# A change to a kernel

A Trainium2 kernel in raw Bass. Each change is traced through the code before it is run; then its result is given, and at the end why.

## The inputs

From the reference program:

~~~python
D_MODEL = 1024
BATCH = 1
SEQ = 512
DEPTH = 2
GLA_HEADS = 4
GLA_DK = 64
GLA_DV = 128
GLA_GATE_RANK = 16
GLA_GATE_TEMP = 16.0
GLA_CHUNK = 64
NSA_HEADS = 8
NSA_KV_GROUPS = 2
NSA_HPG = NSA_HEADS // NSA_KV_GROUPS
NSA_DH = 64
NSA_CMP_BLOCK = 32
NSA_CMP_STRIDE = 16
NSA_CMP_HIDDEN = 128
NSA_SEL_BLOCK = 64
NSA_TOPN = 16
NSA_WINDOW = 512
NSA_QBLOCK = 128
NSA_BRANCHES = 3
SGU_WIDTH = 2 * D_MODEL
SGU_GROUPS = 8
SGU_CHUNK = 128
FFN_HIDDEN = 4 * D_MODEL
NORM_EPS = 1e-6
NEG_BIG = -1e30
POS_BIG = 1e30
EVEN_PROJ_SIZES = (GLA_HEADS * GLA_DK, GLA_HEADS * GLA_DK, GLA_HEADS * GLA_DV, GLA_GATE_RANK, GLA_HEADS * GLA_DV, NSA_HEADS * NSA_DH, NSA_KV_GROUPS * NSA_DH, NSA_KV_GROUPS * NSA_DH, NSA_KV_GROUPS * NSA_DH, NSA_KV_GROUPS * NSA_DH, NSA_KV_GROUPS * NSA_DH, NSA_KV_GROUPS * NSA_DH, NSA_HEADS * NSA_BRANCHES)
EVEN_PROJ_WIDTH = sum(EVEN_PROJ_SIZES)
EVEN_MIX_WIDTH = GLA_HEADS * GLA_DV + NSA_HEADS * NSA_DH
DEPTH_2 = 1
HEAD_DIM = 64
N_HEADS_B = 4
def setup_inputs(seed=0):
    out = dict(first_inputs(seed))
    for name, value in second_inputs(seed + 1).items():
        if name != "x":
            out[name + "_2"] = value
    return out
def setup_inputs(seed=0):
    import zlib
    import numpy as np
    out = dict(_drawn_inputs(seed))
    spreads = {}
    factors = {'nsa_gate_b': 4.701,
     'o_ln_g': 3.8,
     'o_ln_b': 8.0,
     'b_ada_2': 6.216,
     'norm_mix_2': 8.0,
     'norm_ffn_2': 8.0,
     'norm_final_2': 2.781}
    for name, (base, spread) in spreads.items():
        noise = np.random.default_rng([zlib.crc32(name.encode()), seed]).standard_normal(out[name].shape)
        drawn = base * np.exp(spread * noise) if base else spread * noise
        out[name] = jnp.asarray(drawn.astype(out[name].dtype))
    for name, factor in factors.items():
        out[name] = (out[name] * factor).astype(out[name].dtype)
    return out
~~~

## The kernel

This version passes the check below. Parts that the changes do not touch are left out, as marked.

~~~python
from contextlib import ExitStack
import numpy as np
import concourse.bass as bass
from concourse import mybir
F32 = mybir.dt.float32
F32R = mybir.dt.float32r
I32 = mybir.dt.int32
ALU = mybir.AluOpType
ACT = mybir.ActivationFunctionType
AX = mybir.AxisListType
P = 128
SEQ, D = 512, 1024
# ... lines 13 to 34 left out
    def link(self, instruction):
        instruction.then_inc(self.semaphore, 1)
        self.n = self.n + 1
        self.engine.wait_ge(self.semaphore, self.n)
    def enter(self, it, links):
        self.base, self.links = self.n, links
# ... lines 41 to 44 left out
    def __init__(self, first, count, unit, done, per):
        self.first, self.count, self.unit, self.done, self.per = first, count, unit, done, per
E_IN = ("small", "gq", "gk", "gv0", "kc", "gv1", "nq0", "nq1", "ks_kw", "vs_vw", "gr0", "gr1")
def plan():
    order = [("e_in", len(E_IN), 2), ("e_out", 4, 0),
             ("f0_up0", 6, 2), ("f0_down0", 6, 0), ("f0_up1", 6, 2), ("f0_down1", 6, 0),
             ("f0_up2", 4, 2), ("f0_down2", 4, 0),
             ("o_u0", 2, 2), ("o_v", 8, 2), ("o_u", 6, 2), ("o_out", 8, 0),
             ("f1_up0", 6, 2), ("f1_down0", 6, 0), ("f1_up1", 6, 2), ("f1_down1", 6, 0),
             ("f1_up2", 4, 2), ("f1_down2", 4, 0),
             ("s_qk", 6, 2), ("s_va", 3, 2), ("s_small", 1, 1), ("s_qkb", 2, 2), ("s_vb", 1, 2),
             ("s_gate", 8, 2), ("s_upa", 1, 8), ("s_upb", 1, 8), ("s_out", 4, 0),
             ("g_up0", 12, 2), ("g_down0", 6, 0), ("g_up1", 10, 2), ("g_down1", 5, 0)]
    stages, n, u, done = {}, 0, 0, 0
    for name, count, units in order:
        stages[name] = Stage(n, count, u, done, units or 1)
        n += count
        u += count * units
        done += count * units if units else count + 3
    return stages, n, u
def program(nc, A, out):
    S, N_TILES, N_UNITS = plan()
    TWO_PIECES = tuple(E_IN.index(name) for name in ("small", "ks_kw", "vs_vw"))
    ctx = ExitStack()
    def loaded(n):
        return 16 * (n // 2 + 1) + 16 * sum(t <= n and t % 2 == n % 2 for t in TWO_PIECES)
    def tiles(eng, stage, body):
        pairs = stage.count // 2
        if pairs > 1:
            with eng.Fori(0, pairs) as it:
                body(it * 2, 0, it)
                body(it * 2 + 1, 1, it)
        elif pairs:
            body(0, 0, 0)
            body(1, 1, 0)
        if stage.count % 2:
            body(stage.count - 1, 0, pairs)
    with ctx:
        def sb(name, shape, dt=F32):
            return ctx.enter_context(nc.sbuf_tensor(name, shape, dt))
        KB_ = 256
        arena = [0]
        def place(name, shape, at_kb, dt=F32):
            stack = ExitStack()
            if at_kb:
                arena[0] += 1
                stack.enter_context(nc.sbuf_tensor(f"pad{arena[0]}", [P, int(at_kb * KB_)], F32))
            t = stack.enter_context(nc.sbuf_tensor(name, shape, dt))
            stack.close()
            return t
        h = sb("h", [P, NT, D])
        w_raw = sb("w_raw", [P, 2, TILE])
        w_hi = sb("w_hi", [P, 2, TILE], F32R)
        w_lo = sb("w_lo", [P, 2, TILE], F32R)
        key_parts = place("key_parts", [P, 4, SEQ], 0, F32R)
        g1_row = sb("g1_row", [P, D])
# ... lines 101 to 106 stand in the diff
        col_mod = sb("col_mod", [P, 4, DK])
        small = sb("small", [P, 64])
        ss = sb("ss", [P, 16])
        rstd = sb("rstd", [P, 16])
        root = sb("root", [P, 17])
        neg_half = sb("neg_half", [P, 1])
        att_stat = sb("att_stat", [P, 2, 16])
        chunk_decay = sb("chunk_decay", [P, 2, 8])
        branch_gate = sb("branch_gate", [P, NT, NG_COLS])
        col_gain = cols[:, 0:48].rearrange("p (g k) -> p g k", g=6)
        c_col = cols[:, 48:56]
        b_ada_col = cols[:, 56:104]
        ln_g_col = cols[:, 104:120]
        ln_b_col = cols[:, 120:136]
        b_gate = cols[:, 136:138]
        gla_norm = cols[:, 138:142]
        cmp_pos = cols[:, 142:174].rearrange("p (x a) -> p x a", x=2)
        b_forget = sb("b_forget", [4, 1])
        f_pick = sb("f_pick", [P, 4], F32R)
        key_part_f = place("key_part_f", [P, SEQ], 0, F32R)
        f_row = sb("f_row", [P, SEQ])
        W_, M_, R_, E_, X_, Y_ = 0, 4, 20, 24, 34, 66
        work = place("work", [P, 2, SEQ], W_)
        const_rows = place("const_rows", [P, 3, P], W_)
        m = place("m", [P, NT, D], M_)
        row_gain = place("row_gain", [P, D], R_)
        x_hi = place("x_hi", [P, DK, SEQ], X_, F32R)
        x_lo = place("x_lo", [P, DK, SEQ], X_ + 16, F32R)
# ... lines 135 to 140 stand in the diff
        nq_s = place("nq_s", [P, 8, SEQ], Y_ + 16, F32R)
        key_parts_y = place("key_parts_y", [P, 2, SEQ], Y_ + 32, F32R)
        x_c = place("x_c", [P, 4, SEQ], Y_ + 36)
        o_gla = place("o_gla", [P, 4, SEQ], Y_ + 36)
        g_v = place("g_v", [P, NT, 512], Y_ + 44)
        v_sw = place("v_sw", [P, NT, 4, HD], Y_ + 52)
        k_end = place("k_end", [P, 2, SEQ], Y_ + 56.25)
        k_end_t = place("k_end_t", [P, 2, P], Y_ + 60.25)
        gla_mask = place("gla_mask", [P, P], Y_ + 61.25)
        key_part_k = place("key_part_k", [P, SEQ], Y_ + 60.25, F32R)
        cmp_one = place("cmp_one", [P, NT, 32], Y_ + 61.75)
        cmp_hid = place("cmp_hid", [P, 4, 32], Y_ + 62.25)
        k_cmp = place("k_cmp", [P, 2, 32], Y_ + 62.75)
        cmp_add = place("cmp_add", [P, NT, 32], Y_ + 63)
        cmp_x = [place("cmp_x_k", [P, 2, 8, 2, CMP_N], W_), place("cmp_x_v", [P, 2, 8, 2, CMP_N], M_)]
        cmp_rows = place("cmp_rows", [P, P], M_ + 4)
        v_cmp = place("v_cmp", [P, NT, 2, HD], W_)
        gn_sum = place("gn_sum", [P, SEQ], W_ + 2)
        key_hi = [[key_parts[:, 0, :], key_parts[:, 1, :]], [key_parts[:, 2, :], key_parts[:, 3, :]]]
        key_lo = [[key_parts_y[:, 0, :], key_parts_y[:, 1, :]], [key_part_f[:, :], key_part_k[:, :]]]
        cmp_w1 = [place("cmp_w1_k", [P, 16, P], E_), place("cmp_w1_v", [P, 16, P], Y_ + 8)]
        am = place("am", [P, 2, 2, P], E_ + 8)
        cum = place("cum", [P, 2, SEQ], M_)
        t1 = place("t1", [P, 2, SEQ], M_ + 4)
        state = place("state", [P, 2, 8, P], M_ + 8)
        gn_square = place("gn_square", [P, 4, SEQ], M_ + 8)
        cmp_p = place("cmp_p", [P, 8, NT, 32], M_)
        cmp_pt = place("cmp_pt", [P, 8, P], M_ + 4)
        w_gate = place("w_gate", [P, 256], R_)
        gate_rows = place("gate_rows", [P, NG_COLS], R_ + 1)
        cmp_w2 = place("cmp_w2", [P, 2, HD], R_ + 1.5)
        keep = place("keep", [P, SEQ], R_ + 2)
        n_causal = place("n_causal", [P, SEQ], R_ + 2)
        n_prob = place("n_prob", [P, 2, 2, SEQ], E_)
        n_prob_t = [place("n_prob_t0", [P, 2, SEQ], M_ + 8), place("n_prob_t1", [P, 2, SEQ], M_ + 12),
                    place("n_prob_t2", [P, 2, SEQ], Y_ + 56.25)]
        nsa_hi = place("nsa_hi", [P, 4, SEQ], Y_, F32R)
        nsa_lo = place("nsa_lo", [P, 4, SEQ], Y_ + 44, F32R)
        gla_hi = place("gla_hi", [P, 4, SEQ], X_, F32R)
        gla_lo = place("gla_lo", [P, 4, SEQ], X_ + 16, F32R)
        u_t = place("u_t", [P, 8, SEQ], M_)
        v_ln = place("v_ln", [P, NT, SGU], Y_ + 32)
        y_hi = place("y_hi", [P, 16, SEQ], Y_, F32R)
        y_lo = place("y_lo", [P, NT, SGU], Y_ + 32, F32R)
        w_s = place("w_s", [P, 8, P], E_)
        w_sum = place("w_sum", [P, 8, P], E_)
        w_st = place("w_st", [P, 8, P], E_ + 4)
        bn = place("bn", [P, NT, 4, 6], E_ + 8)
        mv = place("mv", [P, NT, 2], E_ + 8.75)
        b_s_row = place("b_s_row", [P, 8, P], R_)
        small_row = place("small_row", [P, P], E_ + 9)
        q_k = place("q_k", [P, 12, SEQ], Y_)
        gate_t = place("gate_t", [P, 2 * DK, SEQ], Y_)
        bias_near = place("bias_near", [P, SLOTS, 256], Y_ + 24)
        bias_far = place("bias_far", [P, 2, SLOTS, 224], Y_ + 28)
        q_kb = place("q_kb", [P, 4, SEQ], Y_ + 36)
# ... lines 197 to 207 left out
        col_no = place("col_no", [P, 260], Y_ + 48, I32)
# ... lines 209 to 217 left out
        ps = ctx.enter_context(nc.psum_tensor("ps", [P, 8, 512], F32))
# ... lines 219 to 253 left out
        f_made, f_sum, up_ready = sem("f_made"), sem("f_sum"), sem("up_ready")
# ... lines 255 to 261 left out
        ada_sum, ada_mm, ada_mod, c_ready = sem("ada_sum"), sem("ada_mm"), sem("ada_mod"), sem("c_ready")
# ... lines 263 to 308 left out
        ada_count = {(0, 0): 1, (1, 0): 2, (2, 0): 3, (2, 1): 4, (3, 0): 5, (4, 0): 6, (5, 0): 7, (5, 1): 8}
# ... lines 310 to 454 left out
            load(n, n % 2, [(by8(w_raw, n % 2)[:, :, 0:P], w_s2[:, :, FZ:FZ + P])])
            load_listed("s_qkb", w_s2, [QB, KB])
            load_listed("s_vb", w_s2, [VB])
            load_cols("s_gate", w_s2, GZA)
            load_rows("s_upa", w_ua, 0)
            load_rows("s_upb", w_ub, 0)
            load_rows("s_out", w_out2, 0)
            load_pairs("g_up0", w_g1, 0)
            row(A["norm_final_2"])
            load_rows("g_down0", w_g2, 0)
            load_pairs("g_up1", w_g1, 12)
            load_rows("g_down1", w_g2, 12)
            ends = [(t, slice(0, D)) for t in range(3)] + [(3, slice(0, D // 2)), (3, slice(D // 2, D))]
            for i, (t, cols) in enumerate(ends):
                sp.wait_ge(final_done, 5 if t == 3 else i + 1)
                sp.dma_start(out[0].rearrange("(t p) d -> p t d", p=P)[:, t, cols], m[:, t, cols]).then_inc(stored, 16)
            sp.wait_ge(stored, 16 * len(ends))
        @block.gpsimd
        def _(pool):
            chain = Chain(pool, pool_chain)
            nc.gpsimd.memset(ident[:, :], 0.0).then_inc(pool_chain, 1)
            nc.gpsimd.memset(causal[:, :], 0.0).then_inc(pool_chain, 1)
            nc.gpsimd.memset(gla_mask[:, :], 1.0).then_inc(pool_chain, 1)
            nc.gpsimd.memset(keep[:, :], 1.0).then_inc(pool_chain, 1)
            nc.gpsimd.memset(cmp_add[:, :, :], 0.0).then_inc(pool_chain, 1)
            nc.gpsimd.memset(cmp_one[:, :, :], 1.0).then_inc(pool_chain, 1)
            chain.n = 6
            chain.link(nc.gpsimd.memset(neg_half[:, :], -0.5))
            chain.link(nc.gpsimd.affine_select(out=ident[:, :], in_=ident[:, :], compare_op=ALU.not_equal, fill=1.0,
                                               base=0, pattern=[[-1, P]], channel_multiplier=1))
            chain.link(nc.gpsimd.affine_select(out=causal[:, :], in_=causal[:, :], compare_op=ALU.is_ge, fill=NEG,
                                               base=0, pattern=[[-1, P]], channel_multiplier=1))
            nc.gpsimd.memset(small[:, 22:23], EPS)
            nc.gpsimd.memset(ones[:, :], 1.0).then_inc(consts_made, 1)
            chain.link(nc.gpsimd.affine_select(out=gla_mask[:, :], in_=gla_mask[:, :], compare_op=ALU.is_ge, fill=0.0,
                                               base=0, pattern=[[1, P]], channel_multiplier=-1))
            chain.link(nc.gpsimd.affine_select(out=gla_mask[:, CH:P], in_=gla_mask[:, CH:P], compare_op=ALU.is_ge,
                                               fill=0.0, base=-CH, pattern=[[0, CH]], channel_multiplier=1))
            nc.gpsimd.memset(am[:, :, :, :], 0.0)
            nc.gpsimd.memset(cmp_hid[:, :, :], 0.0)
            nc.gpsimd.memset(small[:, 21:22], 4.0 * EPS)
            pool.wait_ge(w_hi_ready, 1)
            used = [by8(w_, 0)[:, :, P:2 * P] for w_ in (w_lo, w_raw, w_hi)]
            nc.gpsimd.tensor_tensor(used[0], used[1], used[2].bitcast(F32), ALU.subtract).then_inc(w_lo_ready, 1)
            for t in range(NT):
                for tile_, fill in ((cmp_add, NEG), (cmp_one, 0.0)):
                    nc.gpsimd.affine_select(out=tile_[:, t, :], in_=tile_[:, t, :], compare_op=ALU.is_ge, fill=fill,
                                            base=P * t - (CMP_BLOCK - 1), pattern=[[-CMP_STRIDE, 32]],
                                            channel_multiplier=1)
            nc.gpsimd.memset(keep[:, 0:SEQ:CH], 0.0).then_inc(e_masks, 1)
            pool.wait_ge(cmp_mm, 1)
            nc.gpsimd.memset(v_cmp[:, :, :, :], 0.0).then_inc(e_masks, 1)
            for hd in range(GLA_HEADS):
                pool.wait_ge(bank_free, 4 + DENSE_E + hd + 1)
                pool.wait_ge(gn_done, hd + 1)
                nc.gpsimd.tensor_tensor(o_gla[:, hd, :], o_gla[:, hd, :], e_t[:, 4 + hd, :], ALU.mult).then_inc(gla_value, 1)
# ... lines 511 to 517 stand in the diff
                        .then_inc(ada_loaded[s], 16)
                    if k:
                        ada_use(cc, k - 1)
                ada_use(cc, DK - 1)
            def ada_use(cc, k):
                s = k % 2
                ada_n[s] += 16
                pool.wait_ge(ada_loaded[s], ada_n[s])
                if k == 0:
                    chain.link(nc.gpsimd.tensor_scalar(ada_acc[:, cc % 2, :], ada_w[:, s, :], c_col[:, k:k + 1], None, ALU.mult))
                    return
                chain.link(nc.gpsimd.tensor_scalar(ada_w[:, s, :], ada_w[:, s, :], c_col[:, k:k + 1], None, ALU.mult))
# ... lines 530 to 535 stand in the diff
                ada_chunk(cc)
            pool.wait_ge(ws_loaded, 16)
            for g in range(8):
                last_ = nc.gpsimd.affine_select(out=w_s[:, g, :], in_=w_s[:, g, :], compare_op=ALU.is_ge,
                                                fill=0.0, base=0, pattern=[[-1, P]], channel_multiplier=1)
            last_.then_inc(s_masks, 1)
            for t in range(NT):
                pool.wait_ge(ln_stat, t + 1)
                chain.link(nc.gpsimd.tensor_scalar(mv[:, t, 1:2], mv[:, t, 1:2], EPS, None, ALU.add))
                nc.gpsimd.tensor_tensor(mv[:, t, 1:2], mv[:, t, 1:2], neg_half[:, 0:1],
                                        ALU.pow).then_inc(ln_rstd, 1)
# ... lines 547 to 552 stand in the diff
                pool.wait_ge(bank_free, 4 + S["s_upb"].unit + f + 1)
                nc.gpsimd.tensor_tensor(gate_of(f), gate_of(f), gate_of(DK + f),
                                        ALU.add).then_inc(y_value, 1)
        @block.scalar
        def _(act):
            chain = Chain(act, act_chain)
            def split_hi(n, slot, arrived, used):
                act.wait_ge(w_loaded[slot], arrived)
                if not isinstance(used, int) or used > 0:
                    act.wait_ge(mm_done, used)
                nc.scalar.activation(w_hi[:, slot, :], w_raw[:, slot, :], ACT.Copy).then_inc(w_hi_ready, 1)
            def split_next(st, i, q, it):
                n = st.first + q + 1
                if isinstance(i, int) and st.first + i + 1 >= N_TILES:
                    return
                if isinstance(i, int) and isinstance(it, int):
                    n = st.first + i + 1
                    split_hi(n, n % 2, loaded(n), i * st.per + st.done)
                else:
                    split_hi(i + (st.first + 1), n % 2, it * (loaded(n + 2) - loaded(n)) + loaded(n),
                             i * st.per + st.done)
            def unit_wait(st, i, f, per=2):
                act.wait_ge(mm_done, i * per + (st.done + f + 1))
            def bank(st, q, f):
                return (st.unit + 2 * q + f) % 4
            def take_up(name, body):
                st = S[name]
                def turn(i, q, it):
                    split_next(st, i, q, it)
                    for f in range(2):
                        unit_wait(st, i, f)
                        body(i, q, f, bank(st, q, f))
                tiles(act, st, turn)
            def splits(name):
                tiles(act, S[name], lambda i, q, it: split_next(S[name], i, q, it))
            def square_m(t, e, src, dst):
                c = e % 16
                return nc.scalar.activation(dst, src, ACT.Square, scale=1.0 / 32.0, accum_out=ss[:, c:c + 1])
            def root_of(t, e, src, dst):
                c = e % 16
                chain.link(square_m(t, e, src, dst))
                nc.scalar.activation(root[:, c:c + 1], ss[:, c:c + 1], ACT.Sqrt, bias=small[:, 22:23]).then_inc(squares, 1)
            def root_table():
                nc.scalar.activation(root[:, 16:17], small[:, 22:23], ACT.Sqrt)
            def bank_pair(t):
                return ps_flat[:, t * 1024:(t + 1) * 1024]
            def first_hi():
                for k in range(DK):
                    act.wait_ge(xt_done, k + 1)
                    nc.scalar.activation(x_hi[:, k, :], ps[:, k, :], ACT.Copy, scale=col_gain[:, 0, k:k + 1]).then_inc(x_hi_ready, 1)
            def turned_hi(p, a):
                for k in range(DK):
                    src, dst, gain = turned_piece(p, a, k), x_hi[:, k, 256 * a:256 * a + 256], col_gain[:, p, k:k + 1]
                    act.wait_ge(xt_done, x_base(p, a) + (3, 4, 3, 4, 7, 8, 7, 8)[k])
                    if k in (2, 3, 6, 7) or (k >= 2 and p >= 4):
                        act.wait_ge(x_ready, x_base(p, a) + k - 1)
# ... lines 609 to 1140 left out
        def _(dve):
            chain = Chain(dve, dve_chain)
            def split_lo(n, slot):
                dve.wait_ge(w_hi_ready, n + 1)
                nc.vector.tensor_tensor(w_lo[:, slot, :], w_raw[:, slot, :], w_hi[:, slot, :].bitcast(F32),
                                        ALU.subtract).then_inc(w_lo_ready, 1)
# ... lines 1147 to 1164 left out
            def first_lo():
                for k in range(DK):
                    dve.wait_ge(x_hi_ready, k + 1)
                    nc.vector.scalar_tensor_tensor(x_lo[:, k, :], ps[:, k, :], col_gain[:, 0, k:k + 1],
                                                   x_hi[:, k, :].bitcast(F32), ALU.mult, ALU.subtract).then_inc(x_ready, 1)
            def turned_lo(p, a):
                for k in range(DK):
                    hi, dst = x_hi[:, k, 256 * a:256 * a + 256], x_lo[:, k, 256 * a:256 * a + 256]
                    dve.wait_ge(x_hi_ready, x_base(p, a) + k + 1)
                    if p >= 4 and k % 2:
                        rest = work[:, k // 2 % 2, 256:512]
                        chain.link(nc.vector.scalar_tensor_tensor(rest, turned_piece(p, a, k), col_gain[:, p, k:k + 1],
                                                                  hi.bitcast(F32), ALU.mult, ALU.subtract))
                        o = nc.vector.tensor_scalar(dst, rest, col_bias[:, p - 4, k:k + 1], None, ALU.add)
                    elif p >= 4:
                        o = nc.vector.tensor_tensor(dst, work[:, k // 2 % 2, 0:256], hi.bitcast(F32), ALU.subtract)
                    else:
                        o = nc.vector.scalar_tensor_tensor(dst, turned_piece(p, a, k), col_gain[:, p, k:k + 1],
                                                           hi.bitcast(F32), ALU.mult, ALU.subtract)
                    o.then_inc(x_ready, 1)
            def head_split_lo(p, i):
                n = S[HEADS[p]].first + i
                dve.wait_ge(w_hi_ready, n + 1)
                nc.vector.tensor_tensor(head_lo[p, i][:, :], w_raw[:, n % 2, :], head_hi[p, i][:, :].bitcast(F32),
                                        ALU.subtract).then_inc(w_lo_ready, 1)
            def split_counted(n):
                dve.wait_ge(w_lo_ready, n)
                split_lo(n, n % 2)
            def splits_halved(name, first=0):
                st = S[name]
                for i in range(first, st.count - 1):
                    split_next(st, i, i)
            def post(pass_no, e, partial, row_no, p):
                n = S[HEADS[p]].first
                dve.wait_ge(rows_loaded, 16 * row_no)
                def gained(t):
                    dve.wait_ge(squares, e + 2 * (t // 2) + t + 1)
                    chain.link(nc.vector.tensor_tensor(m[:, t, :], m[:, t, :] if partial and t < 2 else bank_pair(t),
                                                       row_gain[:, :], ALU.mult))
                def joined(t):
                    q = e + 2 * (t // 2) + t
                    rooted(q)
                    nc.vector.scalar_tensor_tensor(h[:, t, :], m[:, t, :], rstd[:, q % 16:q % 16 + 1], h[:, t, :],
                                                   ALU.mult, ALU.add).then_inc(h_ready, 1)
                head_split_lo(p, 0)
                for t in (0, 1):
                    if partial:
                        add_sum(pass_no, t)
                    if t == 0:
                        gained(0)
                joined(0)
                gained(1)
                joined(1)
                normed(0, e + 2)
                normed(1, e + 3)
                head_split_lo(p, 1)
                turned_lo(p, 0)
                for t in (2, 3):
                    gained(t)
                    joined(t)
                normed(2, e + 6)
                normed(3, e + 7)
                turned_lo(p, 1)
                dve.wait_ge(w_lo_ready, n + 2)
                split_lo(n + 2, n % 2)
            def add_sum(pass_no, t):
                dve.wait_ge(mm_done, sum_done(pass_no, t))
                nc.vector.tensor_tensor(m[:, t, :], m[:, t, :], bank_pair(t), ALU.add).then_inc(m_added, 1)
            nc.vector.memset(small[:, 16:17], 0.0).then_inc(h2_ready, 2)
            nc.vector.memset(small[:, 17:18], 0.0).then_inc(gate_used, 2)
            def square_x(t):
                dve.wait_ge(x_loaded[t], 16)
                nc.vector.tensor_tensor_reduce(out=m[:, t, :], in0=h[:, t, :], in1=h[:, t, :], scale=1.0 / D, scalar=0.0,
# ... lines 1238 to 1243 stand in the diff
            square_x(3)
            normed(2, 2)
            normed(3, 3)
            first_lo()
            for which, (first, count) in ((1, (32, 88)), (2, (120, 54))):
                dve.wait_ge(consts_turned, which + 1)
                nc.vector.tensor_copy(cols[:, first:first + count], ps[:, 2 + which, 0:count]).then_inc(consts_taken, 1)
            split_counted(1)
            def gate_sums():
                dve.wait_ge(e_masks, 1)
                for b_ in range(2):
                    dve.wait_ge(gla_pre, b_ + 1)
                    chain.link(nc.vector.tensor_scalar(cum[:, b_, :], cum[:, b_, :], 0.0, None, ALU.min))
                    chain.link(nc.vector.tensor_tensor(cum[:, b_, :], cum[:, b_, :], t1[:, b_, :], ALU.subtract))
                    chain.link(nc.vector.tensor_scalar(cum[:, b_, :], cum[:, b_, :], 1.0 / 16.0, None, ALU.mult))
                    chain.link(nc.vector.tensor_tensor_scan(cum[:, b_, :], keep[:, :], cum[:, b_, :], 0.0,
                                                            ALU.mult, ALU.add))
                    c3 = cum[:, b_, :].rearrange("p (n c) -> p n c", c=CH)
                    nc.vector.tensor_tensor(k_end[:, b_, :].rearrange("p (n c) -> p n c", c=CH),
                                            c3[:, :, CH - 1:CH].broadcast_to([P, 8, CH]), c3,
                                            ALU.subtract).then_inc(gla_log, 1)
            def decayed():
                dve.wait_ge(bank_free, 4 + 6)
                for b_ in range(2):
                    dve.wait_ge(gla_exp, b_ + 1)
                    nc.vector.tensor_tensor(e_t[:, b_, :], e_t[:, b_, :], t1[:, b_, :], ALU.mult)
                    chain.link(nc.vector.tensor_tensor(k_end[:, b_, :], k_end[:, b_, :], e_t[:, 2 + b_, :], ALU.mult))
                    nc.vector.tensor_tensor(e_t[:, 2 + b_, :], e_t[:, 2 + b_, :], cum[:, b_, :], ALU.mult).then_inc(gla_ops, 1)
            def cmp_blocks(step):
                x, part = divmod(step, 2)
                for g in range(2):
                    src = x_c[:, 2 * x + g, :].rearrange("p (c s) -> p s c", s=CMP_STRIDE)
                    o = nc.vector.tensor_tensor(
                        cmp_x[x][:, part, :, g, :], src[:, 0:CMP_STRIDE:2, part:part + CMP_N],
                        cmp_pos[:, x, 8 * part:8 * part + 8].unsqueeze(2).broadcast_to([P, 8, CMP_N]), ALU.add)
                o.then_inc(cmp_x_ready, 1)
            def keep_causal(v):
                dve.wait_ge(gla_a, v + 1)
                if v >= 2:
                    dve.wait_ge(gla_o, v - 1)
                for j in range(2):
                    o = nc.vector.copy_predicated(am[:, v % 2, j, :], gla_mask[:, :].bitcast(I32),
                                                  ps[:, 3 + j, 0:P])
                o.then_inc(gla_am, 1)
            def next_states(v):
                b_, t = divmod(v, 4)
                dve.wait_ge(gla_ds, v + 1)
                for c in range(2 if t < 3 else 1):
                    n = 2 * t + c
                    chain.link(nc.vector.scalar_tensor_tensor(
                        state[:, b_, n + 1, :], state[:, b_, n, :], chunk_decay[:, b_, n:n + 1],
                        ps[:, 3 + c, 2 * P:3 * P], ALU.mult, ALU.add))
                dve.sem_inc(gla_s, 1)
            def cmp_max(w):
                stat = small[:, 32 + 16 * w:48 + 16 * w]
                part = cmp_p[:, 4 * w:4 * w + 4, :, :]
                dve.wait_ge(cmp_scored, w + 1)
                add = nc.vector.tensor_tensor(
                    part, ps[:, 7, :].rearrange("p (t h c) -> p h t c", h=4, t=NT),
                    cmp_add[:, :, :].unsqueeze(1).broadcast_to([P, 4, NT, 32]), ALU.add)
# ... lines 1304 to 1307 left out
                nc.vector.tensor_tensor(flat, flat, stat.unsqueeze(2).broadcast_to([P, 16, 32]),
                                        ALU.subtract).then_inc(cmp_less, 1)
            def cmp_scale(w):
# ... lines 1311 to 1314 left out
                chain.link(nc.vector.tensor_tensor(part, part, cmp_one[:, :, :].unsqueeze(1).broadcast_to([P, 4, NT, 32]),
# ... lines 1316 to 1323 left out
                nc.vector.tensor_tensor(flat, flat, stat.unsqueeze(2).broadcast_to([P, 16, 32]),
# ... lines 1325 to 1329 left out
            def heads_low(x):
                bank_ = x % 3
                for z in range(2):
# ... lines 1333 to 1335 left out
                    o = nc.vector.scalar_tensor_tensor(nq_s[other, hd, :], ps[r, bank_, :], HD ** -0.5,
                                                       nq_s[r, hd, :].bitcast(F32), ALU.mult, ALU.subtract)
                o.then_inc(bank_free, 1)
            def keys_low(x):
                bank_, f = x % 3, x - 16
                for g in range(2):
                    r, other = slice(g * HD, (g + 1) * HD), slice((1 - g) * HD, (2 - g) * HD)
                    dve.wait_ge(heads_hi, 8 + 4 * f + 2 * g + 2)
                    for dst in (r, other):
                        o = nc.vector.tensor_tensor(key_lo[f][g][dst, :], ps[r, bank_, :],
                                                    key_hi[f][g][r, :].bitcast(F32), ALU.subtract)
                o.then_inc(bank_free, 1)
            def in_between(x):
                if x == 2:
                    gate_sums()
                if x == 3:
                    dve.wait_ge(e_loaded, 16 * 3)
                    dve.wait_ge(bank_free, 4 + 3)
                    nc.vector.tensor_tensor(branch_gate[:, :, :], branch_gate[:, :, :],
                                            gate_rows[:, :].unsqueeze(1).broadcast_to([P, NT, NG_COLS]),
# ... lines 1356 to 1415 left out
            def n_take(pair):
# ... lines 1417 to 1421 left out
                nc.vector.tensor_tensor(lo, src, hi.bitcast(F32), ALU.subtract).then_inc(n_taken, 1)
# ... lines 1423 to 1429 left out
            def gla_part(hd):
                dve.wait_ge(gla_hi_ready, hd + 1)
                nc.vector.tensor_tensor(gla_lo[:, hd, :], o_gla[:, hd, :], gla_hi[:, hd, :].bitcast(F32),
                                        ALU.subtract).then_inc(gla_ready, 1)
            def split_lo_part(n, part):
                dve.wait_ge(w_hi_ready, n + 1)
                c = slice(part * TILE // 2, (part + 1) * TILE // 2)
                o = nc.vector.tensor_tensor(w_lo[:, n % 2, c], w_raw[:, n % 2, c], w_hi[:, n % 2, c].bitcast(F32), ALU.subtract)
# ... lines 1438 to 1466 left out
            def two_parts(hi, lo, src):
                chain.link(nc.vector.tensor_copy(hi, src))
                return nc.vector.tensor_tensor(lo, src, hi.bitcast(F32), ALU.subtract)
# ... lines 1470 to 1485 left out
            def ada_take(cc, half, b_):
                dve.wait_ge(ada_mm, ada_count[cc, half])
                if cc in (2, 5):
                    row_, cols_ = g1_row if cc == 2 else g2_row, slice(half * 512, half * 512 + 512)
# ... lines 1490 to 1492 left out
            def ada_columns(cc, b_):
                j = ada_column[cc]
                dve.wait_ge(ada_turned, j + 1)
                chain.link(nc.vector.tensor_tensor(
                    col_mod[:, j, :].rearrange("p (c h) -> p c h", h=2),
                    ps[:, b_, 0:256].rearrange("p (h c x) -> p c h x", h=2, x=32)[:, :, :, 0],
                    b_ada_col[:, DK * cc:DK * cc + DK].rearrange("p (c h) -> p c h", h=2), ALU.add))
# ... lines 1500 to 1527 left out
            def y_part(f):
                dve.wait_ge(y_hi_ready, f + 1)
                nc.vector.tensor_tensor(y_lo[:, :, f * P:(f + 1) * P], work[:, f % 2, :].rearrange("p (n c) -> p n c", c=P),
                                        y_hi[:, f, :].bitcast(F32).rearrange("p (n c) -> p n c", c=P),
                                        ALU.subtract).then_inc(y_ready, 1)
            def gated(f):
# ... lines 1534 to 1540 left out
                nc.vector.scalar_tensor_tensor(w4, ps[:, 4 + f % 4, :].rearrange("p (n c) -> p n c", c=P),
                                               ln_g_col[:, f:f + 1], r.unsqueeze(1).broadcast_to([P, NT, P]),
# ... lines 1543 to 1551 left out
            for i in range(st.count):
                split_next(st, i, i)
                if i == 0:
# ... lines 1555 to 1557 left out
                    for t in range(NT):
                        dve.wait_ge(ln_rstd, t + 1)
                        nc.vector.tensor_scalar(v_ln[:, t, :], v_ln[:, t, :], mv[:, t, 0:1], mv[:, t, 1:2],
                                                ALU.subtract, ALU.mult).then_inc(ln_done, 1)
# ... lines 1562 to 1639 left out
            def take_pair(pair):
# ... lines 1641 to 1651 left out
                nc.vector.tensor_tensor(lo, src, hi.bitcast(F32), ALU.subtract).then_inc(a_taken, 1)
# ... lines 1653 to 1656 left out
            def forget_sum():
# ... lines 1658 to 1660 left out
                chain.link(nc.vector.tensor_tensor(fb, fb, fa, ALU.subtract))
                chain.link(nc.vector.tensor_tensor_scan(fa, ones[0:4, 0:1].broadcast_to([4, SEQ]), fb, 0.0,
# ... lines 1663 to 1666 left out
                nc.vector.tensor_tensor(f_two[32:36, :], fa, f_two[0:4, :].bitcast(F32), ALU.subtract).then_inc(f_made, 1)
# ... lines 1668 to 1670 left out
            def forget_rest():
# ... lines 1672 to 1675 left out
                chain.link(nc.vector.tensor_tensor(lo[:, :, 0:4], by8(w_raw, n % 2)[:, :, 0:4], hi[:, :, 0:4].bitcast(F32),
                                                   ALU.subtract))
                nc.vector.tensor_copy(hi[:, :, 32:36], lo[:, :, 0:4].bitcast(F32)).then_inc(w_lo_ready, 1)
            def split_half(n, part):
# ... lines 1680 to 1682 left out
                o = nc.vector.tensor_tensor(w_lo[:, n % 2, c], w_raw[:, n % 2, c], w_hi[:, n % 2, c].bitcast(F32), ALU.subtract)
# ... lines 1684 to 1737 left out
            def mg_part(f):
                dve.wait_ge(y_hi_ready, 16 + f + 1)
                nc.vector.tensor_tensor(mg_lo[:, f, :], gate_of(f), mg_hi[:, f, :].bitcast(F32),
                                        ALU.subtract).then_inc(mg_ready, 1)
# ... lines 1742 to 1831 left out
        def _(pe):
# ... lines 1833 to 1836 left out
            def warm(count):
                for _ in range(count):
                    nc.tensor.matmul(ps[:, 7, 3 * P:4 * P], ones[:, :], ident[:, :], start=True, stop=True)
# ... lines 1840 to 2169 left out
            def gn_sums():
                pe.wait_ge(gn_sq, 1)
                for hd in range(GLA_HEADS):
                    o = nc.tensor.matmul(ps[32 * hd:32 * hd + 32, 4, :], ones[:, 0:32], gn_square[:, hd, :], start=True, stop=True)
                o.then_inc(gn_mm, 1)
            def gn_spreads():
                pe.wait_ge(gn_rs, 1)
                for hd in range(GLA_HEADS):
                    r = slice(32 * hd, 32 * hd + 32)
                    nc.tensor.matmul(ps[:, 3 + hd, :], ident[r, 32 * hd:32 * hd + 1].broadcast_to([32, P]), gn_sum[r, :],
# ... lines 2180 to 2255 left out
                i, f = divmod(x, 2)
                if k == 0:
                    pe.wait_ge(w_lo_ready, i + 1)
                    pe.wait_ge(cmp_kept, 2)
                    if x > DENSE_E:
                        pe.wait_ge(bank_free, 4 + x)
                hi, lo, blk = by8(w_hi, i % 2), by8(w_lo, i % 2), slice(f * P, (f + 1) * P)
                o = mm3(ps[:, 7, :], hi[:, k, blk], lo[:, k, blk], x_hi[:, k, :], x_lo[:, k, :], k == 0, k == DK - 1)
                if k == DK - 1:
                    o.then_inc(mm_done, 1)
            for k in range(2):
                fill_r(DENSE_E, k)
            n_scores(0)
            n_scores(1)
            for k in range(2, DK):
                fill_r(DENSE_E, k)
            def e_part(i, t):
                st = S["e_out"]
                pe.wait_ge(w_lo_ready, st.first + i + 1)
                s, toks = (st.first + i) % 2, slice(t * P, (t + 1) * P)
                hi, lo = by2(w_hi, s), by2(w_lo, s)
                src_hi, src_lo = (gla_hi, gla_lo) if E_OUT[i] < 2 else (nsa_hi, nsa_lo)
                for half in range(2):
                    for kk in range(2):
                        k, cols_ = (2 * E_OUT[i] + kk) % 4, slice(half * 512, half * 512 + 512)
                        o = mm3(ps[:, 2 * t + half, :], src_hi[:, k, toks], src_lo[:, k, toks], hi[:, kk, cols_], lo[:, kk, cols_],
                                i == 0 and kk == 0, i == 3 and kk == 1)
                return o
            for u in range(N_N):
                if u + 2 < N_N:
                    n_scores(u + 2)
                if u >= 3 and u % 2:
                    n_values((u - 3) // 2, 0)
                    n_values((u - 3) // 2, 1)
                n_turn(u, 0)
                n_turn(u, 1)
                for x, k in r_during(u):
                    fill_r(x, k)
            pe.wait_ge(n_taken, N_N // 4)
            pe.wait_ge(n_exped, 2 * (N_N - 1))
            pe.wait_ge(w_lo_ready, S["e_out"].first + 1)
            e_part(0, 0)
            n_values(N_N // 2 - 1, 0)
            n_values(N_N // 2 - 1, 1)
            e_part(0, 1)
            pe.wait_ge(n_taken, N_N // 2)
            pe.wait_ge(bank_free, 4 + 2 * len(E_IN))
            e_part(0, 2)
            e_part(0, 3).then_inc(mm_done, 1)
            pe.wait_ge(gla_ready, 4)
            for t in range(NT):
                o = e_part(1, t)
            o.then_inc(mm_done, 1)
            tail("e_out", e_part, 1)
            def ada(st, i, cc, half):
                b_ = ada_bank(st, i)
# ... lines 2312 to 2319 stand in the diff
                                             ada_acc[:, cc % 2, c * 256:(c + 1) * 256], start=True, stop=True)
                o.then_inc(ada_mm, 1)
            def ada_turn(st, i, cc):
                b_ = ada_bank(st, i)
                pe.wait_ge(bank_free, st.unit + 2 * i + 4)
                pe.wait_ge(ada_rows, ada_count[cc, 0])
                for half in range(2):
                    o = nc.tensor.transpose(ps[:, b_, half * P:(half + 1) * P], ada_r[:, half * P:(half + 1) * P], ident[:, :])
                o.then_inc(ada_turned, 1)
            def mlp_layer(l, first_pass, frees):
                for part in range(3):
                    sums, turns = ada_sum_at.get((l, part), {}), ada_turn_at.get((l, part), {})
                    st = S[f"f{l}_up{part}"]
                    def bank_read(i, f, sums=sums, turns=turns):
                        if f == 0 and i - 1 in sums:
                            pe.wait_ge(ada_rows, ada_count[sums[i - 1]])
                        if f == 0 and i - 1 in turns:
                            pe.wait_ge(ada_mod, ada_column[turns[i - 1]] + 1)
                    if part:
                        pe.wait_ge(acc_free, frees + 2 * part)
                    if part == 0:
                        head(1 if l == 0 else 3)
                    for i in range(0 if part else 2, st.count):
                        turned_tile(st, i, None, None, bank_read)
                        if i in turns:
                            ada_turn(st, i, turns[i])
                        if i in sums:
                            ada(st, i, *sums[i])
                    summed(f"f{l}_down{part}", first_pass + part, h2_hi, h2_lo, h2_ready, 2 + h2_base(f"f{l}_{part}"),
                           before=2 + 2 * l, ada_last=ada_count[sums[st.count - 1]] if st.count - 1 in sums else None)
            mlp_layer(0, 1, 0)
            def mixed(f):
                if f == 0:
                    pe.wait_ge(ln_done, 4)
                    pe.wait_ge(ws_copied, 4)
                if f >= 4:
                    pe.wait_ge(mix_evac, f - 3)
                for t in range(NT):
                    o = nc.tensor.matmul(ps[:, 4 + f % 4, t * P:(t + 1) * P], v_ln[:, t, f * P:(f + 1) * P],
                                         w_st[:, f // 2, :], start=True, stop=True)
                o.then_inc(mix_mm, 1)
            def after_unit(i, f):
                for y in mixed_after.get(4 + 2 * i + f, ()):
                    mixed(y)
            head(2)
            st = S["o_v"]
            for i in range(st.count):
                wide_tile(st, i)
                if i == 1:
                    pe.wait_ge(x_ready, x_base(3, 0))
                    pe.wait_ge(s_masks, 1)
                    for g in range(8):
                        o = nc.tensor.transpose(ps[:, 4 + g // 4, (g % 4) * P:(g % 4 + 1) * P], w_s[:, g, :], ident[:, :])
                        if g % 4 == 3:
                            o.then_inc(ws_mm, 1)
                if i == 3:
                    for half in range(2):
                        pe.wait_ge(ws_copied, half + 1)
                        nc.tensor.matmul(ps[:, 6 + half, :], ones[:, :],
# ... lines 2379 to 2412 left out
            def s_scores(u):
# ... lines 2414 to 2420 left out
                if not dil_:
                    n, hd = P * (t + 1), 2 * it + half
                    nc.tensor.matmul(ps[:, s, 0:n], q_kb[r, it, toks], q_kb[r, 2 + it, 0:n], start=True, stop=False)
                    nc.tensor.matmul(ps[:, s, 0:n], f_pick[:, hd:hd + 1].broadcast_to([P, P]), f_two[:, 0:n],
# ... lines 2425 to 2527 left out
            def pair_scores(pair):
# ... lines 2529 to 2533 left out
                if not dil_:
# ... lines 2535 to 2537 left out
                    for s, r in heads:
                        nc.tensor.matmul(ps[:, s, 0:n], f_pick[:, 2 * it + s:2 * it + s + 1].broadcast_to([P, P]),
# ... lines 2540 to 2611 left out
~~~

## The check

Each version is built for the chip and then run in the instruction-level simulator with its race detector on. The run must end, and the outputs must be finite and agree with the reference within bounds. A version can fail by a data race, a semaphore race, a deadlock, NaN or inf, wrong values, a read of memory that it has not written, or a refusal by the build. The simulator fills memory that was never written with NaN and refuses most reads of bytes that still belong to an earlier tile.

## Change 1, to the kernel above

~~~diff
--- before.py
+++ after.py
@@ -101,6 +101,7 @@
         g2_row = sb("g2_row", [P, D])
         ident = sb("ident", [P, P])
         ones = sb("ones", [P, P])
+        ones_r = sb("ones_r", [P, 8], F32R)
         causal = sb("causal", [P, P])
         cols = sb("cols", [P, 174])
         col_bias = sb("col_bias", [P, 2, DK])
@@ -135,6 +136,7 @@
         h2_hi = place("h2_hi", [P, 12, SEQ], Y_, F32R)
         h2_lo = place("h2_lo", [P, 12, SEQ], Y_ + 24, F32R)
         ada_w = place("ada_w", [P, 2, 1024], Y_ + 48)
+        ada_parts = place("ada_parts", [P, 2, 1024], Y_ + 48, F32R)
         ada_acc = place("ada_acc", [P, 2, 1024], E_)
         ada_r = place("ada_r", [P, 256], E_ + 8)
         e_t = place("e_t", [P, 8, SEQ], Y_)
@@ -511,7 +513,7 @@
             ada_n = [0, 0]
             def ada_chunk(cc):
                 if cc >= 2:
-                    pool.wait_ge(ada_mm, ada_count[cc - 2, 1 if cc - 2 in (2, 5) else 0])
+                    pool.wait_ge(ada_mm, ada_count[(2, 1) if cc == 3 else (cc - 2, 1 if cc == 4 else 0)])
                 for k in range(DK):
                     s = k % 2
                     pool.dma_start(ada_w[:, s, :], A["w_ada_2"][0, k * P:(k + 1) * P, cc * 1024:(cc + 1) * 1024])\
@@ -530,6 +532,10 @@
                 add = nc.gpsimd.tensor_tensor(ada_acc[:, cc % 2, :], ada_acc[:, cc % 2, :], ada_w[:, s, :], ALU.add)
                 chain.link(add)
                 if k == DK - 1:
+                    if cc in (2, 5):
+                        chain.link(nc.gpsimd.tensor_copy(ada_parts[:, 0, :], ada_acc[:, cc % 2, :]))
+                        chain.link(nc.gpsimd.tensor_tensor(ada_parts[:, 1, :], ada_acc[:, cc % 2, :],
+                                                           ada_parts[:, 0, :].bitcast(F32), ALU.subtract))
                     pool.sem_inc(ada_sum, 1)
             pool.wait_ge(c_ready, 1)
             for cc in range(3):
@@ -547,6 +553,7 @@
             pool.wait_ge(h2_ready, 2 + h2_base("f1_0") + 6)
             for cc in range(3, 6):
                 ada_chunk(cc)
+            pool.wait_ge(ada_mm, ada_count[5, 1])
             nc.gpsimd.iota(col_no[:, 0:256], pattern=[[1, 256]], base=0, channel_multiplier=0).then_inc(f_made, 1)
             nc.gpsimd.iota(col_no[:, 256:257], pattern=[[0, 1]], base=0, channel_multiplier=1).then_inc(f_made, 1)
             for f in range(DK):
@@ -1238,6 +1245,7 @@
                                                op0=ALU.mult, op1=ALU.add, accum_out=ss[:, t:t + 1]).then_inc(x_squares, 1)
             square_x(1)
             dve.wait_ge(consts_turned, 1)
+            nc.vector.tensor_copy(ones_r[:, :], ones[:, 0:8])
             nc.vector.tensor_copy(cols[:, 0:32], ps[:, 0, 0:32]).then_inc(consts_taken, 1)
             normed(0, 0)
             normed(1, 1)
@@ -2312,8 +2320,9 @@
                 pe.wait_ge(bank_free, st.unit + 2 * i + 4)
                 pe.wait_ge(ada_sum, cc + 1)
                 if cc in (2, 5):
-                    o = nc.tensor.matmul(ps[:, b_, :], ones[:, :], ada_acc[:, cc % 2, half * 512:(half + 1) * 512],
-                                         start=True, stop=True)
+                    for z in range(2):
+                        o = nc.tensor.matmul(ps[:, b_, :], ones_r[:, 0:1].broadcast_to([P, P]), ada_parts[:, z, half * 512:(half + 1) * 512],
+                                             start=(z == 0), stop=(z == 1))
                 else:
                     for c in range(4):
                         o = nc.tensor.matmul(ps[32 * c:32 * c + 32, b_, 0:256], ones[:, 0:32],
~~~

### Trace

1. The hunks, in order.
 - `ones_r`: new [P, 8] F32R tensor after `ones`, 32 bytes a partition.
 - `ada_parts`: new F32R name over the bytes of `ada_w`, Y_+48 to Y_+56 KiB.
 - `ada_chunk`: the key of the wait on `ada_mm`.
 - `ada_use`: at the last k of cc 2 and 5, two Pool instructions write both halves of `ada_parts`.
 - Pool, before the iotas: a new wait on `ada_mm`.
 - Vector: a copy of `ones` into `ones_r` before the first `cols` copy.
 - PE, `ada`: for cc 2 and 5, one fp32 matmul becomes two F32R matmuls into bank b_.

2. Space. By the bytes the printed names imply, with TILE 2048 (`by8` pieces of 256), DK 8 and NG_COLS 24:
 - `h` 16384, the three weight buffers 49152, `g1_row` and `g2_row` 8192, `ident`/`ones`/`causal` 1536: 75264.
 - `cols` 696, `col_bias` 64, `col_mod` 128, `small` 256, `ss` 64, `rstd` 64, `root` 68, `neg_half` 4, `att_stat` 128, `chunk_decay` 64, `branch_gate` 384, `b_forget` 4, `f_pick` 16, `f_row` 2048: 3988, giving 79252.
 - The arena's printed end is `v_ln` and `y_lo` at Y_+32 plus 32 KiB, so 130 KiB = 133120. Total 212372, and 212404 with `ones_r`.
 The Trainium skill's SBUF page gives about 208 KiB usable, about 212,800 bytes. That leaves about 400 bytes; rounding odd sizes to 32 bytes takes about 108 more. It fits as far as the printed names go; lines 197 to 217 hide some. `key_parts` at offset 0 covers exactly the 8 KiB of `g1_row` and `g2_row`, so `ones_r`, which comes after `ones`, lies under no overlay of that base.

3. Is `ones_r` written before it is read, and from a finished `ones`? Pool writes `ones` with `.then_inc(consts_made, 1)`. The Vector copy stands behind `dve.wait_ge(consts_turned, 1)`, whose increments follow PE work on the constants; that PE work needs `ident`, published only through `consts_made`, although its own wait is in left-out lines. The copy has no increment, but the next Vector instruction carries `consts_taken`, and the queue is strict FIFO. PE reaches `ada` many Vector increments later, after `first_lo` and the whole e stage. Copying 1.0 gives exactly 1.0 in F32R.

4. Does writing `ada_parts` destroy `ada_w` data still needed? In cc=2, DMAs alternate s = 0,1. k=6 uses slot 0 and k=7 slot 1. Every multiply and add is `chain.link`ed, and each DMA was awaited by `ada_use`. At k=7 the link on `add` has returned before the copy to `ada_parts[:, 0, :]` starts, so both slots are spent. The copy is linked before the subtract reads it; the subtract is linked before `pool.sem_inc(ada_sum, 1)`. Pool's eight cores each see finished data, and PE's `pe.wait_ge(ada_sum, cc + 1)` covers both halves.

5. Operand rules. Pool already writes F32R with `tensor_tensor(... ALU.subtract)` into `w_lo`, and reads a bitcast F32R operand there. All new Pool operands are in SBUF. The stationary `ones_r[:, 0:1].broadcast_to([P, P])` has the form of `f_pick[:, hd:hd + 1].broadcast_to([P, P])`, also F32R. Moving 512 columns into `ps[:, b_, :]` fills one bank. Both matmul operands are F32R. Nothing here breaks a printed rule.

6. Accumulation. z=0 has start True, stop False; z=1 has start False, stop True. They are adjacent on PE, into the same bank and columns, so the second adds to the first. `o` after the loop is the z=1 matmul, so `ada_mm` rises once per half, as before, and the counts 3, 4, 7, 8 stand. The bank wait on `bank_free` is untouched.

7. Values. hi + lo reconstructs `ada_acc` nearly to fp32, and the stationary is exact ones. Each output row is the sum over 128 partitions of both parts. If Pool's copy did not round, lo would be zero and some precision would go; the Trainium skill does not say how the F32R write rounds. The kernel's many hi/lo splits, Pool's `w_lo` among them, rest on rounding at the write, so finite and close values are expected.

8. When may the next chunk's DMA overwrite `ada_parts`? The new key: cc=2 gives (0, 0), wait 1; cc=3 gives (2, 1), wait 4; cc=4 gives (2, 1), wait 4; cc=5 gives (3, 0), wait 5. Every key exists. Before, cc=3 waited on (1, 0), value 2, which would have let the DMA overwrite the parts of cc=2; 4 comes after both halves are read. `ada_acc` slot 1 at cc=3 needs value 2, which 4 includes. Only PE increments `ada_mm`.

9. Can the stronger wait at cc=3 deadlock? From Pool, PE needs only `ada_sum` ≥ 3 for cc=2, given before Pool enters the masks. Had the half (2, 1) been scheduled in the later MLP layer, it would still stand ahead of cc=3 on PE, with nothing owed by Pool. The cc=4 wait already required 4 in the same place.

10. Does anything else overwrite Y_+48 to Y_+56 before PE reads the parts of cc=2? h2 ends at Y_+48. `v_ln` and `y_lo` cover it in the o stage. The old kernel read `ada_acc` slot 0 at E_ for cc=2, and `w_s` lies on those bytes: hence both halves had to be read before the `w_s` load, which belongs to the o stage. `v_ln` takes o_v results, after that PE work. Before the parts, `nsa_lo` reaches Y_+52, but the `ada_w` DMAs already wrote those bytes after `c_ready`.

11. And after cc=5? `col_no` at Y_+48 is written by Pool's first iota; formerly Pool's own order was enough. Now PE may still be reading, and `pool.wait_ge(ada_mm, ada_count[5, 1])` waits for 8, closing that. PE's cc=5 halves need `ada_sum` 6, already incremented, and sit in `mlp_layer`, ahead of the s stage that uses `f_made`: no cycle. Other names placed there are in lines left out; s-stage results come from PE work later than those halves.

12. Weighing: the riskiest access is PE reading `ada_parts` over the DMA landing buffer. The wait for 4 at cc=3 closes the first reuse, and the wait for 8 before the iota closes the last. Initialisation, accumulation flags and space hold on the printed lines. What remains is hidden placements and Pool's rounding. The forecast is a pass.

Verdict before the run: it passes the check (chance of passing: 87 in 100).

### Result

The version passed the check.

## Why change 1 passed

A near version failed with a data race:

~~~text
RaceCondition: Single-core race (core 0)
READ(ada_parts) without proper synchronization with prior op WRITE(col_no) which is Pool instruction #195, but this READ is only synchronized with Pool instructions through #194.
Prior Instruction I-1184 :  PL Iota out=[dt.int32@col_no_set:[[260, 128], [1, 256]]] pattern=[[1, 256]] base=0 channel_multiplier=0  update:S[f_made]++1
Current Instruction I-13146 :  PE Matmult wait:S[ada_sum]>=6 out=[dt.float32@ps_set+1536:[[4096, 128], [1, 512]]] in=[dt.float32r@ada_parts_set:[[2048, 128], [1, 512]], dt.float32r@ones_r_set:[[8, 128], [0, 128]]] start_tensor_calc=True stop_tensor_calc=False tile_size=(128, 128) tile_position=(0, 0) 
~~~

From that version to this one:

~~~diff
--- before.py
+++ after.py
@@ -514,5 +514,5 @@
             def ada_chunk(cc):
                 if cc >= 2:
-                    pool.wait_ge(ada_mm, ada_count[cc - 2, 1 if cc - 2 in (2, 5) else 0])
+                    pool.wait_ge(ada_mm, ada_count[(2, 1) if cc == 3 else (cc - 2, 1 if cc == 4 else 0)])
                 for k in range(DK):
                     s = k % 2
@@ -554,4 +554,5 @@
             for cc in range(3, 6):
                 ada_chunk(cc)
+            pool.wait_ge(ada_mm, ada_count[5, 1])
             nc.gpsimd.iota(col_no[:, 0:256], pattern=[[1, 256]], base=0, channel_multiplier=0).then_inc(f_made, 1)
             nc.gpsimd.iota(col_no[:, 256:257], pattern=[[0, 1]], base=0, channel_multiplier=1).then_inc(f_made, 1)
~~~

PE now reads `ada_parts`, which shares Y_+48 with `ada_w` and `col_no`. Before the change, PE read `ada_acc` at E_, so Pool's own order sufficed before the iota.

The near version went from `ada_chunk(5)` straight to the iota. Its message names the pair: Pool `Iota` #195 writing `col_no`, and a PE `Matmult` with `wait:S[ada_sum]>=6` reading `ada_parts`. That wait is `cc + 1` for cc=5, and `start_tensor_calc=True` marks z=0. PE was ordered after Pool only through #194, and nothing made the iota follow the read. The iota's 256 int32 values fill 1024 bytes, the first 256 columns of part 0.

`pool.wait_ge(ada_mm, ada_count[5, 1])` asks for 8. Each half's increment sits on its z=1 matmul, so 8 comes only after both halves have read both parts. The matmuls need `ada_sum` 6, which Pool has already given, so the wait makes no cycle.

The rule comes from message and code: a write over reused bytes must wait for the completion of a reader on another engine. The `cc == 3` key similarly orders the next chunk's DMA after cc=2; the message does not show that wait was needed.

The trace in hindsight. Step 11 decided it: it asked who overwrites the parts after cc=5 and closed it with the wait for 8.

Step 8 overstates: "which would have let the DMA overwrite the parts of cc=2". `pool.wait_ge(h2_ready, 2 + h2_base("f1_0") + 6)` also stands before cc=3. If cc=2's halves run in `mlp_layer(0)`, as step 10 implies, PE order likely already protected them; `ada_sum_at` is not printed. The near run reported the iota, not that DMA.

The sums in step 2 recount correctly, 212404 and about 400 left. Steps 2, 3 and 10 rested partly on left-out lines, and step 7 guessed Pool's rounding. The pass settles space and values for build and simulator; rounding on a chip is not run.

To carry over. When an operand moves to bytes shared with other buffers, list every later writer of those bytes and check that each waits for the new reader's completion; order on the old writer's engine no longer suffices once another engine reads them.
